# A change to a kernel

A Trainium2 kernel in Tile. Each change is traced through the code before it is run; then its result is given, and at the end why.

## The inputs

From the reference program:

~~~python
D_MODEL = 1024
BATCH = 1
SEQ = 256
DEPTH = 1
A_HEADS = 8
A_KV_HEADS = 2
A_HEAD_DIM = 64
IDX_HEADS = 8
IDX_DIM = 64
TOPK_MAX = 256
B_HEADS = 8
B_HEAD_DIM = 64
A_WIDTH = A_HEADS * A_HEAD_DIM
B_WIDTH = B_HEADS * B_HEAD_DIM
MIX_WIDTH = A_WIDTH + B_WIDTH
A_KV_WIDTH = A_KV_HEADS * A_HEAD_DIM
IDX_Q_WIDTH = IDX_HEADS * IDX_DIM
IN_SPLITS = (A_WIDTH, A_KV_WIDTH, A_KV_WIDTH, IDX_Q_WIDTH, IDX_DIM, IDX_HEADS,
             B_WIDTH, B_WIDTH, B_WIDTH, B_HEADS)
IN_COLS = sum(IN_SPLITS)
Q_BLOCK = 128
N_GROUPS = 4
EXPERTS_PER_GROUP = 8
N_EXPERTS = N_GROUPS * EXPERTS_PER_GROUP
TOPK_EXPERT = 2
D_FF_EXPERT = D_MODEL // 4
N_MOD = 6
EPS = 1e-6
HG_HEADS = 4
HG_KDIM = 128
HG_VDIM = 128
HG_WIDTH = HG_HEADS * HG_KDIM
CHUNK = 32
LRU_WIDTH = 512
LRU_BLOCKS = 8
LRU_BLOCK_DIM = LRU_WIDTH // LRU_BLOCKS
CONV_WIDTH = 4
LRU_C = 8.0
D_MIX = HG_WIDTH + LRU_WIDTH
D_IN = 4 * HG_WIDTH + 2 * LRU_WIDTH
D_FF = -(-8 * D_MODEL // (3 * 256)) * 256
def setup_inputs(seed=0):
    out = dict(first_inputs(seed))
    for name, value in second_inputs(seed + 1).items():
        if name != "x":
            out[name + "_2"] = value
    return out
def setup_inputs(seed=0):
    import zlib
    import numpy as np
    out = dict(_drawn_inputs(seed))
    spreads = {}
    factors = {'g_mix': 2.753,
     'g_out_a': 8.0,
     'g_out_b': 8.0,
     'g_ffn': 7.174,
     'b_group': 8.0,
     'b_router': 8.0,
     'g_final': 15.637,
     'mix_norm_w_2': 3.579,
     'hg_norm_w_2': 24.143,
     'lru_ba_2': 55.975,
     'lru_bx_2': 40.81,
     'ffn_norm_w_2': 13.013,
     'final_norm_w_2': 7.468,
     'conv_b_2': 5.985}
    for name, (base, spread) in spreads.items():
        noise = np.random.default_rng([zlib.crc32(name.encode()), seed]).standard_normal(out[name].shape)
        drawn = base * np.exp(spread * noise) if base else spread * noise
        out[name] = __import__('jax').numpy.asarray(drawn.astype(out[name].dtype))
    for name, factor in factors.items():
        out[name] = (out[name] * factor).astype(out[name].dtype)
    return out
~~~

## The kernel

This version passes the check below. Parts that the changes do not touch are left out, as marked.

~~~python
from contextlib import ExitStack
import concourse.bass as bass
import concourse.tile as tile
from concourse import mybir
from concourse._compat import with_exitstack
FT = mybir.dt.float32
FR = mybir.dt.float32r
BF = mybir.dt.bfloat16
I32 = mybir.dt.int32
AF = mybir.ActivationFunctionType
OP = mybir.AluOpType
AX = mybir.AxisListType
PSUM = bass.MemoryType.PSUM
T = 256
D = 1024
EPS = 1e-6
NEG = -(2.0 ** 100)
GONE = -3.0e38
# ... lines 19 to 30 stand in the diff
    pe, act, dve, pool = nc.tensor, nc.scalar, nc.vector, nc.gpsimd
    def dram(name, off, ap):
        a = A[name]
        return bass.AP(tensor=a.tensor, offset=a.offset + off, ap=ap)
    const = ctx.enter_context(tc.tile_pool(name="const", bufs=1))
    raw = ctx.enter_context(tc.tile_pool(name="raw", bufs=RAW1))
    ps = ctx.enter_context(tc.tile_pool(name="ps", bufs=8, space=PSUM))
    small = ctx.enter_context(tc.tile_pool(name="small", bufs=2))
    def bank(shape, name):
        return ps.tile(shape, FT, name=name, tag="bank")
    RAW = 2048
    trickle = []
    def load(name, shape, *src):
        n = 1
        for s in shape:
            n *= s
        t = raw.tile([128, RAW], FT, name=name, tag="raw")
        v = t[:, :n]
        if len(shape) == 2:
            v = v.rearrange("p (a b) -> p a b", a=shape[0])
        for i, s_ in enumerate(src):
            n = shape[0] // len(src)
            tc.keep_in_program_order(nc.sync.dma_start(v[:, n * i:n * i + n] if len(src) > 1 else v, s_))
        for _ in range(2):
            if trickle:
                dst, src_ = trickle.pop(0)
                tc.keep_in_program_order(nc.sync.dma_start(dst, src_))
# ... lines 58 to 62 left out
    def held(ins):
        if holding:
            tc.keep_in_program_order(ins)
# ... lines 66 to 68 left out
    def hilo(hi, lo, src, eng=dve):
        held(act.activation(hi, src, AF.Copy))
        held(eng.tensor_tensor(lo, src, f32(hi), op=OP.subtract))
    def split(src, name, n, eng=dve):
        hi = spl.tile([128, 1024], FR, name=name + "h", tag="hi")[:, :n]
        lo = spl.tile([128, 1024], FR, name=name + "l", tag="lo")[:, :n]
        hilo(hi, lo, src, eng)
        return hi, lo
    def held_pe(ins):
        if len(holding) > 1:
            tc.keep_in_program_order(ins)
    def mm(o, lhsT, rhs, start, stop):
        held_pe(pe.matmul(o, lhsT, rhs, start=start, stop=stop, skip_group_check=True))
    def warm(n):
        if n:
            p = bank([128, 128], "p_warm")
            for _ in range(n):
                tc.keep_in_program_order(
                    pe.matmul(p, ident, ones, start=True, stop=True, skip_group_check=True))
# ... lines 88 to 94 left out
    act.dma_start(bcol, dram("b_ada", 0, [[8, 128], [D, 6], [1, 8]]))
# ... lines 96 to 98 left out
    def ada_piece(v):
        w = wada.setdefault(v, [])
        q = len(w)
        w.append(load(f"wada{v}_{q}", (2, D), dram("w_ada", 2 * q * 6 * D + v * D,
                                                   [[8 * 6 * D, 128], [6 * D, 2], [1, D]])))
    WIN = 2896
    def win_load(c0, n):
        return [load_cols(f"win{c0}_{k}", "w_in", WIN, c0, n, 4 * k, 4) for k in range(2)]
    xt = const.tile([128, 2, D], FT, name="xt")
    modrow = const.tile([128, 2, D], FT, name="modrow")
# ... lines 109 to 111 left out
    raw2 = pr2.enter_context(tc.tile_pool(name="raw2", bufs=RING.count(2)))
# ... lines 113 to 115 left out
    a0 = p1.enter_context(tc.tile_pool(name="a0", bufs=1, side="right"))
# ... lines 117 to 125 left out
    for _ in range(4):
        ada_piece(0)
    tc.keep_in_program_order(nc.sync.dma_start(xt, dram("x", 0, [[D, 128], [128 * D, 2], [1, D]])))
    for _ in range(4):
        ada_piece(1)
    def small_load(dst, src):
        trickle.append((dst, src))
# ... lines 133 to 152 left out
    small_load(wst[:, 1:5], dram("w_router", 0, [[64, 128], [8 * D, 4], [1, 64]]))
# ... lines 154 to 156 left out
    for half in range(2):
        small_load(modrow[32 * half:32 * half + 1, 0, 0:512],
                          dram("b_ada", 2 * D + 512 * half, [[D, 1], [1, 512]]))
    small_load(modrow[0:1, 1], dram("b_ada", 5 * D, [[D, 1], [1, D]]))
# ... lines 161 to 169 left out
    for name in 'bq bq bk 2 2 bk bv bv 3 5 aq kv 2 2 3 3 aq 3 5 5 5 4 4 4 4'.split():
        if name == "kv":
            w_kv = load_cols("wkv", "w_in", WIN, 512, 256, 0, 8)
        elif name in COLS:
            c0, n = COLS[name]
            k = len(later[name])
            later[name].append(load_cols(f"win{c0}_{k}", "w_in", WIN, c0, n, 4 * k, 4))
        else:
            ada_piece(int(name))
    wo = []
    def wob_load():
        for i in range(2):
            wo.append(load(f"wob{i}", (2, D), dram("w_out", (512 + 256 * i) * D,
                                                  [[D, 128], [128 * D, 2], [1, D]])))
    ORDER = [[4 * q + c for c in range(4)] for q in range(NEXP // 4)]
    loads = [(e, k) for u in ORDER for k in "gud" for e in u]
    W, last = {}, []
    def load_experts(n):
        for _ in range(n):
            if not loads:
                return
            i = len(W)
# ... lines 192 to 198 stand in the diff
            if k == "d" and e in ORDER[-1]:
                last.append((v, name, e))
                if len(last) == 4:
                    for o, w in LAST:
                        for v_, n_, e_ in last:
                            tc.keep_in_program_order(
                                nc.sync.dma_start(v_[:, :, o:o + w],
                                                  dram(n_, e_ * D * 256 + o, [[2048, 128], [D, 2], [1, w]])))
            else:
                tc.keep_in_program_order(
                    nc.sync.dma_start(v, dram(name, e * D * 256, [[2048, 128], [shape[1], shape[0]], [1, shape[1]]])))
            W[e, k] = v
    def woa_load():
        for i in range(2):
            w = raw.tile([128, RAW], FT, name=f"woa{i}", tag="raw")
            v = w[:, :2048].rearrange("p (a b) -> p a b", a=2)
            for g in range(2):
                tc.keep_in_program_order(
                    nc.sync.dma_start(v[64 * g:64 * g + 64],
                                      dram("w_out", (g * 256 + 2 * i * 64) * D, [[D, 64], [64 * D, 2], [1, D]])))
            wo.append(v)
    ident = const.tile([128, 128], FT, name="ident")
    pool.memset(ident, 1.0)
    pool.affine_select(ident, ident, pattern=[[-1, 128]], base=0, channel_multiplier=1,
                       compare_op=OP.is_equal, fill=0.0)
    ident_b = const.tile([128, 128], BF, name="ident_b")
    dve.tensor_copy(ident_b, ident)
# ... lines 226 to 235 left out
    for o in range(2):
        dve.tensor_copy(dup[:, 64 * o:64 * o + 64], ident[:80, 0:64])
    maskb = a1.tile([128, 128], BF, name="maskb")
# ... lines 239 to 241 left out
    negsel = a1.tile([128, 8, 128], BF, name="negsel")
# ... lines 243 to 249 left out
    ali = a1.tile([128, 8, T], BF, name="ali")
# ... lines 251 to 254 left out
    trib = const.tile([128, 128], BF, name="trib")
# ... lines 256 to 258 left out
    oneb = const.tile([128, 128], BF, name="oneb")
# ... lines 260 to 267 left out
    cs = const.tile([128, 8], FT, name="cs")
    dve.tensor_mul(cs, sg, c8)
    csr = a1.tile([128, 8, 32], FT, name="csr")
    dve.tensor_copy(csr, cs[:, :, None].to_broadcast([128, 8, 32]))
    modcol = const.tile([128, 4, 8], FT, name="modcol")
    def ada(v):
# ... lines 274 to 286 left out
        if row:
            m = modrow[:, v // 3]
            dve.tensor_tensor(part, p, m[:, 0:512], op=OP.add)
            for half in range(2):
                p = bank([128, 512], "p_row")
                mm(p, selh[:, half, :], part, True, True)
                act.activation(m[:, 512 * half:512 * half + 512], p, AF.Copy)
        else:
            act.activation(part, p, AF.Copy)
# ... lines 296 to 301 left out
    def gate_row():
        m = modrow[:, 1]
        for q in range(4):
            for jj in range(2):
                w = wada[5][q][:, jj]
                act.activation(w, w, AF.Copy, scale=cs[:, 2 * q + jj:2 * q + jj + 1])
                pool.tensor_tensor(m, m, w, op=OP.add)
            yield
    def gate_row_end():
        m = modrow[:, 1]
        b = [bank([128, 512], "p_row") for _ in range(2)]
        for half in range(2):
            mm(b[half], ones, m[:, 512 * half:512 * half + 512], True, True)
        for half in range(2):
            act.activation(m[:, 512 * half:512 * half + 512], b[half], AF.Copy)
# ... lines 317 to 321 left out
    def rstd_of(ssq, n, name, post=None):
        t = small.tile(list(ssq.shape), FT, name=name + "s", tag="ns")
        held(act.activation(t, ssq, AF.Sqrt, bias=epsc[:, 0:1], scale=1.0 / n))
        r = post if post is not None else small.tile(list(ssq.shape), FT, name=name + "r", tag="nr")
        dve.reciprocal(r, t)
        return r
    def sumsq(src, name, junk):
        s = small.tile([128, 1], FT, name=name)
        act.activation(junk, src, AF.Square, accum_out=s)
        return s
    def transpose_block(src, banks, t):
        for j in range(8):
            pe.transpose(banks[j // 2][:, j % 2, t * 128:t * 128 + 128], src[:, j::8], ident)
    def transposes(src, by_column=False):
        out_ = [bank([128, 2, T], "p_tr") for _ in range(4)]
        if by_column:
            for j in range(8):
                for t in range(2):
                    pe.transpose(out_[j // 2][:, j % 2, t * 128:t * 128 + 128], src[:, t, j::8], ident)
        else:
            for t in range(2):
                transpose_block(src[:, t], out_, t)
        return out_
    def scaled(banks, scale, bias, hi, lo, keep):
        for j in range(8):
            p = banks[j // 2][:, j % 2]
            sc = scale[:, j:j + 1]
            if bias is None:
                act.activation(hi[:, j], p, AF.Copy, scale=sc)
                dve.scalar_tensor_tensor(lo[:, j], p, sc, f32(hi[:, j]), op0=OP.mult, op1=OP.subtract)
            else:
# ... lines 353 to 355 left out
                (dve if j % 2 else pool).tensor_tensor(lo[:, j], full, f32(hi[:, j]), op=OP.subtract)
    xn = prob1.rearrange("p (t a) b -> p t (a b)", t=2)
    g0, g1 = ada(0), ada(1)
    for _ in g0:
        pass
    for t in range(2):
        r = rstd_of(sumsq(xt[:, t], "ss", xn[:, t]), D, "rs")
        dve.tensor_scalar(xn[:, t], xt[:, t], r, None, op0=OP.mult)
    next(g1)
    xTb = [bank([128, 2, T], "p_tr") for _ in range(4)]
# ... lines 366 to 368 left out
    for _ in g1:
# ... lines 370 to 383 left out
    cumR = a1.tile([128, T], BF, name="cumR")
# ... lines 385 to 389 left out
    def proj_fm(w, dst, scale, perm=False):
        banks = []
        for jp in range(4):
            def cut(jp=jp):
                src = w[jp // 2][:, 2 * (jp % 2):2 * (jp % 2) + 2, :]
                if not perm:
                    return split(src.rearrange("p a b -> p (a b)"), "wi", 1024)
                hi = spl.tile([128, 1024], FR, name="wih", tag="hi")
                lo = spl.tile([128, 1024], FR, name="wil", tag="lo")
                for jj in range(2):
                    v = [x[:, jj * 512:jj * 512 + 512].rearrange("p (r g d) -> p r g d", r=4, g=2)
                         for x in (hi, lo)]
                    hilo(v[0], v[1], src[:, jj].rearrange("p (g r d) -> p r g d", g=2, r=4))
                return hi, lo
            def prod(hi, lo, jp=jp):
                if jp == 0:
                    banks.extend(bank([128, 2, T], "p_w") for _ in range(2))
# ... lines 407 to 412 left out
                if jp == 3:
                    for b in range(2):
                        act.activation(dst[:, 2 * b:2 * b + 2], banks[b], AF.Copy, scale=scale)
            yield cut, prod
    def proj_ik():
# ... lines 418 to 423 left out
        def prod(hi, lo):
# ... lines 425 to 427 left out
            act.activation(ikw, p, AF.Copy)
        yield cut, prod
    def proj_bv():
        pvb = []
        for jp in range(4):
# ... lines 433 to 435 left out
            def prod(hi, lo, jp=jp):
                if jp == 0:
                    pvb.extend(bank([128, 512], "p_bv") for _ in range(2))
# ... lines 439 to 444 left out
                if jp == 3:
                    for t in range(2):
                        act.activation(bv[:, t], pvb[t], AF.Copy)
            yield cut, prod
    def proj_kv():
        pk = []
        for jq in range(2):
            def cut(jq=jq):
                return split(w_kv[:, 4 * jq:4 * jq + 4, :].rearrange("p a b -> p (a b)"), "wkv", 1024)
            def prod(hi, lo, jq=jq):
# ... lines 455 to 461 left out
                if jq == 1:
                    act.activation(akv, pk[0], AF.Copy)
            yield cut, prod
    trb, add_outs = [], []
    def turn_x(t):
        b = [bank([128, 4, 128], "p_tr") for _ in range(2)]
        for j in range(8):
            held_pe(pe.transpose(b[j // 4][:, j % 4], xt[:, t, j::8], ident))
# ... lines 470 to 478 left out
    def proj_out(part_, oh, ol, rs):
        acc, kept = [], []
        for r in range(4):
            def cut(r=r):
                return split(wo[2 * part_ + r // 2][:, r % 2], "wo", 1024)
            def prod(hi, lo, r=r):
                if r == 0:
                    acc.extend([bank([128, 512], "p_wo") for _ in range(2)] for _ in range(2))
# ... lines 487 to 513 left out
    def forget():
        p = bank([128, T], "p_dup")
        mm(p, dup, ikw, True, True)
        act.activation(ikT, p, AF.Copy)
        p = bank([128, 2, 80], "p_iwt")
        for t in range(2):
            pe.transpose(p[:, t], ikw[:, t * 128:t * 128 + 128], ident[:80, :80])
# ... lines 521 to 530 left out
        dve.scalar_tensor_tensor(lf, z, 0.0, na, op0=OP.min, op1=OP.subtract)
        yield
        p = bank([8, T], "p_lft")
        for t in range(2):
            pe.transpose(p[:, t * 128:t * 128 + 128], lf[:, t], ident)
# ... lines 536 to 539 left out
        dve.tensor_tensor(rest, cum, cumR[0:8], op=OP.subtract)
        dve.tensor_copy(cumR[32:40], rest)
        dve.tensor_tensor(cumR[64:72], rest, cumR[32:40], op=OP.subtract)
        yield
        p = bank([128, 2, 8], "p_cq")
        for t in range(2):
            pe.transpose(p[:, t], cum[:, t * 128:t * 128 + 128], ident[:8, :8])
# ... lines 547 to 549 left out
    def indexer(t):
# ... lines 551 to 557 left out
        rl = prob1 if t else a0.tile([128, 8, n], FT, name="rl", tag="P0")
        banks = [bank([128, hpb, n], "p_dot") for _ in range(nb)]
# ... lines 560 to 584 left out
        sb = a1.tile([128, n], BF, name=f"selb{t}")
# ... lines 586 to 588 left out
    def attn(kind, t):
# ... lines 590 to 593 left out
        if kind == "a" and t == 0:
            p = bank([128, 2, 128], "p_av")
            for t_ in range(2):
                pe.transpose(p[:, t_], akv[:, 1, t_ * 128:t_ * 128 + 128], ident)
            dve.tensor_copy(av, p)
        banks = [bank([128, hpb, n], "p_sc") for _ in range(nb)]
        for k in range(4):
            for o in range(2):
# ... lines 602 to 604 left out
                if kind == "a":
                    mm(d, aqT[rs_, k, ts], akv[rs_, 0, 0:n], True, False)
                    mm(d, ident_b, ali[:, i, T - n:], False, False)
                    mm(d, ident_b, sel[t], False, True)
                else:
                    mm(d, bqT[rs_, k, ts], bkT[rs_, k, 0:n], True, False)
                    mm(d, negsel[:, 2 * k + o], cumR[:, 0:n], False, False)
                    mm(d[:, ts], ident_b, maskb, False, True)
        P = prob1 if t else a0.tile([128, 8, n], FT, name=kind + "P", tag="P0")
# ... lines 614 to 617 left out
        for i, b in enumerate(banks):
            s = slice(i * hpb, (i + 1) * hpb)
            dve.tensor_reduce(mx[:, s], b, axis=AX.X, op=OP.max)
            if kind == "a":
                dve.tensor_scalar(bias[:, s], mx[:, s], -1.0, None, op0=OP.mult)
            else:
                s_ = cumq[:, t].rearrange("p o k -> p (o k)")[:, s]
                dve.tensor_tensor(mx[:, s], mx[:, s], s_, op=OP.add)
                dve.tensor_tensor(bias[:, s], s_, mx[:, s], op=OP.subtract)
            for k in range(hpb):
                h = i * hpb + k
                act.activation(P[:, h], b[:, k], AF.Exp, bias=bias[:, h:h + 1], accum_out=sm[:, h:h + 1])
            if t == 0 or i % 2:
                yield
        for g in range(2):
            g4 = slice(4 * g, 4 * g + 4)
            dve.reciprocal(rc[:, g4], sm[:, g4])
            dve.tensor_tensor(P[:, g4], P[:, g4], rc[:, g4, None].to_broadcast([128, 4, n]), op=OP.mult)
            yield
        PT = a1.tile([128, t + 1, 8, 128], FT, name=kind + "PT", tag="PT", bufs=1)
        for g in range(2):
            for kb in range(t + 1):
                b = bank([128, 4, 128], "p_pt")
                for i in range(4):
                    pe.transpose(b[:, i], P[:, 4 * g + i, kb * 128:kb * 128 + 128], ident)
                if kb or g:
                    act.activation(PT[:, kb, 4 * g:4 * g + 4], b, AF.Copy)
# ... lines 645 to 679 left out
    def tick(n):
# ... lines 681 to 687 left out
        for _ in range(n):
# ... lines 689 to 706 left out
    st = proj_fm(w_iq, iqT, 1.0)
# ... lines 708 to 711 left out
    def loads1():
        wob_load()
        woa_load()
        load_experts(len(RING) - RING.count(3))
        yield
    def turn_rows():
        p_rows = bank([128, 64], "p_rows")
        pe.transpose(p_rows, rows, ident[:64, :64])
# ... lines 720 to 728 left out
    def router_weights():
# ... lines 730 to 739 left out
        mm(p, rbb, ident[:36, :36], True, True)
# ... lines 741 to 744 left out
    work = {"i": st, "k": proj_ik(), "q": proj_fm(w_bq, bqT, 0.125), "b": proj_fm(w_bk, bkT, 1.0), "v": proj_bv(),
            "a": proj_fm(w_aq, aqT, 0.125, perm=True), "n": proj_kv(), "o": proj_out(0, obT, obL, rsb),
            "F": forget(), "X": indexer(1), "Y": indexer(0), "B": attn("b", 0), "C": attn("b", 1),
            "D": attn("a", 0), "E": attn("a", 1), "2": ada(2), "3": ada(3), "4": ada(4), "5": gate_row(),
            "G": gate_out(0), "H": gate_out(1), "T": turn_rows(), "W": loads1(), "R": rstd_b(), "S": rstd_a(),
            "Z": router_weights()}
    p_ = None
    for c in "iiqikqqFqXFXbbYYbbvY5TXXF22XY25XY5v5vYXYXv2BWBa2aaBYBnGB3BC33CCCC3BCanB3C!CR4D4D4D4E4DDDEoEHoEoDEoDEEESZpppp":
        if c == "!":
            flush()
        elif c == "p":
            if p_ is None:
                p_ = proj_out(1, *oa, rsa)
            main([next(p_)], 0)
        elif c.islower():
            main([next(work[c])], 0)
        else:
            next(work[c])
    assert all(next(g, None) is None for g in work.values())
    assert next(p_, None) is None
    flush()
    oaT, oaL = oa
    rbr = const_["rbr"]
# ... lines 768 to 773 stand in the diff
    iota1 = m1.tile([128, 2 * SLOTS], FT, name="iota1")
    pool.iota(iota1, pattern=[[1, 2 * SLOTS]], base=1, channel_multiplier=0,
              allow_small_or_imprecise_dtypes=True)
    gone = m1.tile([128, 2, NEXP], FT, name="gone", tag="gone")
    selb = m1.tile([128, 2, NEXP], BF, name="selb")
    pos1 = m1.tile([128, 2, NEXP], FT, name="pos1")
    rs2 = m1.tile([128, 2], FT, name="rs2")
    ss2 = m1.tile([128, 2, 2], FT, name="ss2")
    q2 = m1.tile([128, 2], FT, name="q2")
    gmx = m1.tile([128, 2], FT, name="gmx")
# ... lines 784 to 794 stand in the diff
    def square(t, half):
        held(act.activation(xn2[:, t, halves[half]], xt[:, t, halves[half]], AF.Square,
                            accum_out=ss2[:, t, half:half + 1]))
    def rstd(t, step):
        if step == 0:
            held(dve.tensor_scalar(q2[:, t:t + 1], ss2[:, t, 0:1], 1.0 / D, EPS, op0=OP.mult, op1=OP.add))
            held(act.activation(ss2[:, t, 1:2], ss2[:, t, 1:2], AF.Sqrt, bias=q2[:, t:t + 1], scale=1.0 / D))
        else:
            held(dve.reciprocal(rs2[:, t:t + 1], ss2[:, t, 1:2]))
    def normed(t):
        held(act.activation(xn2[:, t], xt[:, t], AF.Copy, scale=rs2[:, t:t + 1]))
    def turned(t, half):
        if half:
            held(act.activation(xh[t][1], trb[t][1], AF.Copy))
        else:
            held(dve.tensor_copy(xh[t][0], trb[t][0]))
    def logits(t):
        lgb[t] = bank([128, 36], "p_lg")
        for j in range(8):
            mm(lgb[t], xh[t][j // 4][:, j % 4], wr[:, j], j == 0, j == 7)
    def groups(t):
        l_ = lg[:, t]
        m_, f_, c_, d_ = gmx[:, t:t + 1], gfi[:, t:t + 1], gsel[:, t, 0], gsel[:, t, 1]
        held(dve.scalar_tensor_tensor(l_, lgb[t], rs2[:, t:t + 1], rbr, op0=OP.mult, op1=OP.add))
        held(dve.tensor_reduce(m_, l_[:, 0:4], axis=AX.X, op=OP.max))
        held(dve.scalar_tensor_tensor(c_, l_[:, 0:4], m_, rev, op0=OP.is_equal, op1=OP.mult))
        held(dve.tensor_reduce(f_, c_, axis=AX.X, op=OP.max))
        held(dve.tensor_scalar(d_, c_, f_, -2.0e38, op0=OP.not_equal, op1=OP.mult))
    def experts(t):
        held(dve.tensor_tensor(le32[:, t].rearrange("p (g e) -> p g e", g=4),
                               lg[:, t, 4:36].rearrange("p (g e) -> p g e", g=4),
                               gsel[:, t, 1, :, None].to_broadcast([128, 4, 8]), op=OP.add))
        held(dve.max(top[:, t], le32[:, t]))
        held(dve.tensor_copy(top2[:, t, 0:2], top[:, t, 0:2]))
        held(dve.match_replace(gone[:, t], top2[:, t], le32[:, t], GONE))
        held(dve.tensor_scalar(selb[:, t], gone[:, t], GONE, None, op0=OP.is_equal))
    def rank(t):
        if t:
            mm(pos_[:, 1], oneb, selb[:, 0], False, False)
        mm(pos_[:, t], trib, selb[:, t], t == 0, True)
    def places(t):
# ... lines 836 to 848 stand in the diff
    rstd(0, 0)
    rstd(0, 1)
    add_out(1, 0)
    turned(0, 0)
    normed(0)
    turned(0, 1)
    add_out(1, 1)
    logits(0)
    trb.append(turn_x(1))
    square(1, 0)
    square(1, 1)
    rstd(1, 0)
    groups(0)
    turned(1, 0)
    turned(1, 1)
    rstd(1, 1)
    normed(1)
    warm(5)
    logits(1)
    experts(0)
    rank(0)
    warm(3)
    places(0)
    gather_t(0)
    warm(2)
    groups(1)
    experts(1)
    rank(1)
    places(1)
    warm(0)
    gather_t(1)
# ... lines 880 to 897 stand in the diff
                j = 4 * jq + jj
                if jj % 2:
                    act.activation(xg[:, j], b[:, jj], AF.Identity, bias=bf_[:, j:j + 1], scale=af[:, j:j + 1])
                else:
                    dve.tensor_scalar(xg[:, j], b[:, jj], af[:, j:j + 1], bf_[:, j:j + 1],
# ... lines 903 to 908 stand in the diff
    counts = m1.tile([128, 2, NEXP], FT, name="counts", tag="gone")[:, 0]
    dve.tensor_copy(counts, p)
    nv = m1.tile([128, 2, 2], FT, name="nv")
    dve.tensor_scalar(nv[:, 0], gmx, -1.0, None, op0=OP.mult)
    dve.tensor_scalar(nv[:, 1], top[:, :, 0], -1.0, None, op0=OP.mult)
    pg = m1.tile([128, 2], FT, name="pg")
    w1 = m1.tile([128, 2], FT, name="w1")
    comb = le32
    for t in range(2):
        act.activation(gsel[:, t, 0], lg[:, t, 0:4], AF.Exp, bias=nv[:, 0, t:t + 1], accum_out=pg[:, t:t + 1])
        act.activation(w1[:, t:t + 1], top[:, t, 1:2], AF.Exp, bias=nv[:, 1, t:t + 1])
        act.activation(comb[:, t], le32[:, t], AF.Exp, bias=nv[:, 1, t:t + 1])
    dve.tensor_scalar(w1, w1, 1.0, None, op0=OP.add)
    dve.tensor_tensor(w1, w1, pg, op=OP.mult)
# ... lines 923 to 928 stand in the diff
    dve.tensor_tensor(top1[:, nu:nu + 1], top1[:, 0:1], top1[:, nu - 1:nu], op=OP.max)
    dve.tensor_scalar(top1[:, nu:nu + 1], top1[:, nu:nu + 1], float(SLOTS), None, op0=OP.add)
    dve.tensor_reduce(top1[:, nu + 1:nu + 2], top1[:, 1:nu + 1], axis=AX.X, op=OP.max)
    cnti = m1.tile([128, nu + 2], I32, name="cnti")
    dve.tensor_copy(cnti, top1)
    class Unit:
        pass
    def gate_up(st, k):
        if k == "g":
            st.b = bank([128, 512], "p_gu")
        o = 0 if k == "g" else 256
        for j in range(8):
            for c, e in enumerate(st.es):
                s0 = SLOTS * c
                mm(st.b[SLOTS * c:SLOTS * c + SLOTS, o:o + 256], XG[st.u][:, j, s0:s0 + SLOTS], W[e, k][:, j],
                   j == 0 and o == 0, j == 7)
    def slots(st):
# ... lines 946 to 964 stand in the diff
        b = bank([128, 2, 128], "p_at")
        for f in range(2):
            pe.transpose(b[:, f, :st.n], st.s[:st.n, f::2], ident[:st.n, :st.n])
        st.aT = m1.tile([128, 2, 128], FT, name="aT", tag="aT", bufs=2)
        act.activation(st.aT[:, :, :st.n], b[:, :, :st.n], AF.Copy)
    def down(st, pieces=HALVES):
        for o, w in pieces:
            hs = slice(o, o + w)
            b = bank([128, 512], "p_dn")[:, :w]
            for f in range(2):
                for c, e in enumerate(st.es):
                    cs_ = slice(SLOTS * c, SLOTS * c + SLOTS)
                    mm(b[cs_], st.aT[:, f, cs_], W[e, "d"][:, f, hs], f == 0, f == 1)
            yf = m1.tile([128, 512], FT, name="yf", tag="yf", bufs=YF)[:st.n, :w]
            held(dve.scalar_tensor_tensor(yf, b[:st.n], st.cs[:st.n], modrow[:st.n, 1, hs], op0=OP.mult, op1=OP.mult))
            st.y[o] = yf
    def scatter(st, pieces=HALVES):
        for o, w in pieces:
            for t in range(2):
                hs = slice(o, o + w)
                b = bank([128, 512], "p_sc")[:, :w]
                mm(b, st.PT[:st.n, t], st.y[o], True, True)
                held(dve.tensor_add(xt[:, t, hs], xt[:, t, hs], b))
    def fallback():
        rv = nc.values_load(cnti[0:1, nu + 1:nu + 2])
        with tc.If(rv > 2 * SLOTS):
            over = m1.tile([128, 2, NEXP], FT, name="over", tag="gone")
            for cap, es in ((1, slice(0, 4)), (2, slice(4, NEXP - 4)), (1, slice(NEXP - 4, NEXP))):
                dve.scalar_tensor_tensor(over[:, :, es], pos1[:, :, es], float(cap * SLOTS), comb[:, :, es],
# ... lines 994 to 1004 stand in the diff
            def quarter(name, e, i, n):
                w = m1.tile([128, 512], FT, name="f_w", tag="yf", bufs=YF).rearrange("p (a b) -> p a b", b=n)
                pool.dma_start(w, dram(name, e * D * 256 + i * 512, [[2048, 128], [n, 512 // n], [1, n]]))
                return w
            for e in range(NEXP):
                b = [bank([128, 512], "f_gu") for _ in range(2)]
                for name, o in (("w_gate", 0), ("w_up", 256)):
                    for i in range(4):
                        w = quarter(name, e, i, 256)
                        for t in range(2):
                            for jj in range(2):
                                j = 2 * i + jj
                                mm(b[t][:, o:o + 256], h2f[j][:, t * 128:t * 128 + 128], w[:, jj],
                                   j == 0 and o == 0, j == 7)
                aT = []
                for t in range(2):
                    s_ = m1.tile([128, 512], FT, name="f_s", tag="yf", bufs=YF)[:, :256]
                    act.activation(s_, b[t][:, 0:256], AF.Silu)
                    dve.scalar_tensor_tensor(s_, s_, over[:, t, e:e + 1], b[t][:, 256:512],
                                             op0=OP.mult, op1=OP.mult)
                    p = bank([128, 2, 128], "f_t")
                    for f in range(2):
                        pe.transpose(p[:, f], s_[:, f::2], ident)
                    aT.append(m1.tile([128, 2, 128], FT, name="f_a", tag="aT", bufs=2))
                    act.activation(aT[t], p, AF.Copy)
                p = [[bank([128, 512], "f_d") for _ in range(2)] for _ in range(2)]
# ... lines 1031 to 1035 left out
                for t in range(2):
                    for half in range(2):
                        hs = slice(half * 512, half * 512 + 512)
                        y_ = m1.tile([128, 512], FT, name="f_y", tag="yf", bufs=YF)
                        dve.tensor_mul(y_, p[t][half], modrow[:, 1, hs])
                        dve.tensor_add(xt[:, t, hs], xt[:, t, hs], y_)
    def norm_row(i, n):
        for half in range(2):
            s = slice(half * 512, half * 512 + 512)
            tc.keep_in_program_order(
                pool.dma_start(modrow[0:1, i, s], dram(n, 512 * half, [[D, 1], [1, 512]])))
# ... lines 1047 to 1049 left out
            act.activation(modrow[:, i, s], p, AF.Copy)
            yield
    def constants2():
# ... lines 1053 to 1056 left out
        dve.tensor_tensor(le[:, 0], lb0, lm, op=OP.subtract)
        dve.tensor_tensor(le[:, 1], lb1, lm, op=OP.subtract)
# ... lines 1059 to 1087 left out
    def prepare(u):
        es = ORDER[u]
        onehot(u, pos1[:, :, es[0]:es[0] + 4], iota1[:, 0:SLOTS])
        gather(u)
    def branch(st):
        rv = nc.values_load(cnti[0:1, st.u:st.u + 1])
        with tc.If(rv > SLOTS):
            x = Unit()
            x.u, x.es, x.n, x.y = NEXP + st.u, st.es, st.n, {}
            onehot(x.u, pos1[:, :, st.es[0]:st.es[0] + 4], iota1[:, SLOTS:])
            gather(x.u)
            gate_up(x, "g")
            gate_up(x, "u")
            silu(x)
            slots(x)
            turn(x)
            down(x)
            scatter(x)
    units = []
    for u, es in enumerate(ORDER):
        st = Unit()
# ... lines 1109 to 1132 stand in the diff
                pool.dma_start(gr[8 * i:8 * i + 8], dram(n, 0, [[128, 8], [1, 128]]))
        if k == 2:
            lb, oml, sp8 = constants2()
            p = bank([128, 24], "p_gg")
            pe.transpose(p, gr, ident[:24, :24])
            gcols = const.tile([128, 24], FT, name="gcols")
            dve.tensor_copy(gcols, p)
            gg = const.tile([128, 8], FT, name="gg")
            dve.tensor_mul(gg, gcols[:, 0:8], gcols[:, 8:16])
            nr = norm_row(0, "g_final")
        if 2 <= k <= 5:
            next(nr)
    pr2.close()
    spl = ctx.enter_context(tc.tile_pool(name="spl3", bufs=3, reuse_waits="tile"))
    xp = ctx.enter_context(tc.tile_pool(name="xp", bufs=2, reuse_waits="tile"))
    s2s = small.tile([128, 2], FT, name="s2s")
    s1s = small.tile([128, 2], FT, name="s1s")
    q = const.tile([128, 2], FT, name="q")
    r12 = const.tile([128, 2], FT, name="r12")
    Xh = xp.tile([128, 8, T], FR, name="Xh", tag="X")
    Xl = xp.tile([128, 8, T], FR, name="Xl", tag="X")
    tc.keep_in_program_order(act.activation(small.tile([128, 1], FT, name="nt"), epsc[:, 0:1], AF.Sqrt))
    def features(src, js, g):
        for j0 in js[::2]:
            n = min(2, js[-1] + 1 - j0)
            p = bank([128, 2, T], "p_tr")
            for t in range(2):
                for j in range(j0, j0 + n):
                    held_pe(pe.transpose(p[:, j - j0, t * 128:t * 128 + 128], src[:, t, 128 * j:128 * j + 128], ident))
            for j in range(j0, j0 + n):
                held(act.activation(Xh[:, j], p[:, j - j0], AF.Copy, scale=g[:, j:j + 1]))
                held(dve.scalar_tensor_tensor(Xl[:, j], p[:, j - j0], g[:, j:j + 1], f32(Xh[:, j]),
                                              op0=OP.mult, op1=OP.subtract))
    def w2_load(c0):
        w = []
        for k in range(2):
            n = 2 if c0 == 512 and k == 0 else 1
            src = [dram("w_in_2", (4 * k + 4 * i // n) * 128 * 3072 + c0,
                        [[3072, 128], [128 * 3072, 4 // n], [1, 512]]) for i in range(n)]
            w.append(load(f"w2_{c0}_{k}", (4, 512), *src))
# ... lines 1173 to 1177 left out
    def fm2(w, done, on_pool=()):
        banks = []
        for jp in range(4):
            def prod(hi, lo, jp=jp):
                if jp == 0:
                    banks.extend(bank([128, 2, T], "p_w2") for _ in range(2))
# ... lines 1184 to 1192 left out
    st = fm2(w_f, lambda b: fbanks.extend(b), (0,1,))
# ... lines 1194 to 1209 left out
    b1 = p3.enter_context(tc.tile_pool(name="b1", bufs=1, reuse_waits="tile"))
    wo2 = {i: load(f"wo2_{i}", (2, D), dram("w_out_2", 256 * i * D, [[D, 128], [128 * D, 2], [1, D]]))
           for i in (2, 3, 0, 1)}
    DFF = 2816
    wffn = []
    for fg in range(11):
        src = [[2 * DFF, 128], [128 * 2 * DFF, 8], [1, 256]]
        wffn.append((load(f"wgt{fg}", (8, 256), dram("w_gate_up_2", 256 * fg, src)),
                     load(f"wup{fg}", (8, 256), dram("w_gate_up_2", DFF + 256 * fg, src)),
                     load(f"wdn{fg}", (2, D), dram("w_down_2", 256 * fg * D, [[D, 128], [128 * D, 2], [1, D]]))))
    def tm2(w, done, on_pool=()):
        banks = []
        for jp in range(4):
            def prod(hi, lo, jp=jp):
                if jp == 0:
                    banks.extend(bank([128, 512], "p_w2") for _ in range(2))
# ... lines 1226 to 1251 left out
    def decay():
# ... lines 1253 to 1273 left out
        dve.tensor_tensor(ks.rearrange("p h (c s) -> p (h c) s", s=32),
                          b3[:, :, 31:32].to_broadcast([128, 32, 32]), b3, op=OP.subtract)
# ... lines 1276 to 1288 left out
    def after_v(banks):
        for t in range(2):
            act.activation(v_[:, t], banks[t], AF.Copy, scale=r12[:, t:t + 1])
    scT = b1.tile([128, 2, 4, 128], FT, name="scT")
    kst = b1.tile([128, 2, 4, 128], FT, name="kst")
    def chunks():
# ... lines 1295 to 1298 left out
        for t in range(2):
            ts = slice(t * 128, t * 128 + 128)
            b = bank([128, 4, 128], "p_ks")
            for h in range(4):
                pe.transpose(b[:, h], ks[:, h, ts], ident)
            act.activation(kst[:, t], b, AF.Copy)
# ... lines 1305 to 1387 left out
    def hg_out():
        qd, sg2 = HG["qd"], HG["sg"]
        for t in range(2):
# ... lines 1391 to 1403 left out
            dve.tensor_reduce(s4, o_, axis=AX.X, op=OP.add)
# ... lines 1405 to 1411 left out
        for t in range(2):
            ts = slice(t * 128, t * 128 + 128)
            b = bank([128, 4, 128], "p_ot")
            for h in range(4):
                pe.transpose(b[:, h], HG["og", t][:, h], ident)
            ot = b1.tile([128, 4, 128], FT, name="ot", tag="tm", bufs=3)
            act.activation(ot, b, AF.Copy, scale=col("hg_norm_w_2"))
# ... lines 1419 to 1422 left out
    def out2():
# ... lines 1424 to 1436 left out
        for n_, c in enumerate((4, 5, 6, 7, 0, 1, 2, 3)):
            def prod(hi, lo, n_=n_, c=c):
                if n_ == 0:
                    acc.extend([bank([128, 512], "p_acc") for _ in range(2)] for _ in range(2))
# ... lines 1441 to 1452 left out
    def gate_up2(fg):
        banks = []
        n_ = 0
        for jq in range(2):
            for k in range(2):
                def prod(hi, lo, jq=jq, k=k, n_=n_):
                    if n_ == 0:
                        banks.extend(bank([128, 2, T], "p_gu") for _ in range(2))
# ... lines 1461 to 1466 left out
                    if n_ == 3:
                        for fi in range(2):
                            sl = b1.tile([128, T], FT, name="sl2", tag="sl2", bufs=2)
                            dve.tensor_tensor(sl, banks[fi][:, 0], rB5, op=OP.mult)
                            act.activation(sl, sl, AF.Silu)
                            dve.tensor_tensor(sl, sl, banks[fi][:, 1], op=OP.mult)
                            a_ = b1.tile([128, 2, T], FR, name="a_", tag="tm", bufs=3)
                            hilo(a_[:, 0], a_[:, 1], sl)
# ... lines 1475 to 1479 left out
    def down2(fg):
        for fi in range(2):
            def prod(hi, lo, fi=fi):
                f = 2 * fg + fi
                if f == 0:
                    acc2.extend([bank([128, 512], "p_acc") for _ in range(2)] for _ in range(2))
# ... lines 1486 to 1493 left out
    def over_tokens(r, rB=None):
        d = b1.tile([128, 2, 128], FT, name="diag", tag="tm", bufs=3)
        for t in range(2):
            dve.tensor_scalar(d[:, t], ident, r[:, t:t + 1], None, op0=OP.mult)
# ... lines 1498 to 1501 left out
        held(act.activation(rB, p, AF.Copy))
# ... lines 1503 to 1505 left out
    def stats():
# ... lines 1507 to 1514 left out
        act.activation(q, q, AF.Sqrt, bias=epsc[:, 1:2], scale=1.0 / D)
        act.activation(r1, s1s, AF.Sqrt, bias=epsc[:, 0:1], scale=1.0 / D)
# ... lines 1517 to 1545 left out
    work = {"f": st, "q": fm2(w_q, after_q), "x": fm2(w_x, after_x), "l": fm2(w_lg, after_lg),
            "v": tm2(w_v, after_v), "g": tm2(w_g, after_g), "w": out2(),
            "S": stats(), "D": decay(), "L": lru(), "C": chunks(), "O": lru_out(), "H": hg_out(),
# ... lines 1549 to 1555 left out
    assert all(next(g, None) is None for g in work.values())
    Xh = xp.tile([128, 8, T], FR, name="Xh", tag="X")
    Xl = xp.tile([128, 8, T], FR, name="Xl", tag="X")
# ... lines 1559 to 1561 left out
    def stats5():
        jk = b1.tile([128, 7, 512], FT, name="jk", tag="SS").rearrange("p a b -> p (a b)")
        for t in range(2):
            act.activation(jk[:, t * D:t * D + D], xt[:, t], AF.Square, accum_out=q[:, t:t + 1])
            yield
        act.activation(q, q, AF.Sqrt, bias=epsc[:, 0:1], scale=1.0 / D)
# ... lines 1568 to 1570 left out
    st = gate_up2(0)
# ... lines 1572 to 1595 left out
    tc.keep_in_program_order(act.activation(small.tile([128, 1], FT, name="nt"), epsc[:, 0:1], AF.Sqrt))
# ... lines 1597 to 1602 left out
    def rstd(t):
        held(dve.tensor_scalar(q[:, t:t + 1], ss[:, t, 0:1], 1.0 / D, EPS, op0=OP.mult, op1=OP.add))
        r = ss[:, t, 1:2]
        held(act.activation(r, r, AF.Sqrt, bias=q[:, t:t + 1], scale=1.0 / D))
# ... lines 1607 to 1609 left out
    def times_r(t, half):
        held(act.activation(og_[:, t, half], og_[:, t, half], AF.Copy, scale=ss[:, t, 1:2]))
    def store(t, half, eng):
        tc.keep_in_program_order(eng.dma_start(
            bass.AP(tensor=out.tensor, offset=out.offset + t * 128 * D + half * 512, ap=[[D, 128], [1, 512]]),
# ... lines 1615 to 1638 left out
def kernel(**inputs):
# ... lines 1640 to 1645 left out
    for name in _INS:
        a = np.ascontiguousarray(inputs[name])
        arrays[f"in_{name}_dram"] = a
        A[name] = nc.dram_tensor(f"in_{name}_dram", a.shape, mybir.dt.from_np(a.dtype),
                                 kind="ExternalInput").ap()
    out = nc.dram_tensor("out_0_dram", (1, T, D), FT, kind="ExternalOutput").ap()
# ... lines 1652 to 1655 left out
~~~

## The check

Each version is built for the chip and then run in the instruction-level simulator with its race detector on. The run must end, and the outputs must be finite and agree with the reference within bounds. A version can fail by a data race, a semaphore race, a deadlock, NaN or inf, wrong values, a read of memory that it has not written, or a refusal by the build. The simulator fills memory that was never written with NaN and refuses most reads of bytes that still belong to an earlier tile. Tile gives a tile its slot at its first write; tiles of one tag take their slots in the order in which the code first writes them, while other ready work may be reordered; a deadlock over slots is found when the kernel is built.

## Change 1, to the kernel above

~~~diff
--- before.py
+++ after.py
@@ -19,12 +19,11 @@
 SLOTS = 32
 NEXP = 32
 YF = 2
-XGB = 1
+XGB = 2
 RAW1 = 11
 HALVES = ((0, 512), (512, 512))
 LAST = ((0,512),(512,384),(896,128))
-RING = [1, 1, 2, 2, 1, 1, 1, 1, 1, 2, 1, 1, 2, 2, 1, 1, 3, 3, 3, 3, 3, 3]
-RING2 = [1, 1, 2, 2, 1, 1, 1, 1, 1, 2, 1, 1, 2, 2, 1, 1, 3, 3, 3, 3, 3, 3]
+RING = [1, 1, 2, 2, 1, 1, 1, 1, 1, 2, 1, 1, 2, 2, 1, 1, 3, 3, 3, 3, 3]
 @with_exitstack
 def tile_block(ctx: ExitStack, tc: tile.TileContext, A, out):
     nc = tc.nc
@@ -192,7 +191,7 @@
             e, k = loads.pop(0)
             name = {"g": "w_gate", "u": "w_up", "d": "w_down"}[k]
             shape = (2, D) if k == "d" else (8, 256)
-            n = RING[i] if i < len(RING) else RING2[(i - len(RING)) % len(RING2)]
+            n = RING[i % len(RING)]
             pool_, tag = (raw, "raw") if n == 1 else (raw2, "raw2") if n == 2 else (raw3, "raw3")
             t = pool_.tile([128, RAW], FT, name=f"e{k}", tag=tag)
             v = t.rearrange("p (a b) -> p a b", a=shape[0])
@@ -768,6 +767,7 @@
     p1.close()
     m1 = p2.enter_context(tc.tile_pool(name="m1", bufs=1, side="right", reuse_waits="tile"))
     raw3 = p2.enter_context(tc.tile_pool(name="raw3", bufs=RING.count(3), side="right", reuse_waits="tile"))
+    xn2 = raw3.tile([128, RAW], FT, name="xn2", tag="raw3").rearrange("p (t d) -> p t d", t=2)
     load_experts(RING.count(3))
     lg = m1.tile([128, 2, 36], FT, name="lg")
     le32 = m1.tile([128, 2, NEXP], FT, name="le32", tag="le32")
@@ -784,11 +784,11 @@
     gsel = m1.tile([128, 2, 2, 4], FT, name="gsel")
     gfi = m1.tile([128, 2], FT, name="gfi")
     top = m1.tile([128, 2, 8], FT, name="top")
-    xn2 = m1.tile([128, 2, D], FT, name="xn2", tag="xn2")
+    xn3 = m1.tile([128, 3, 2, 8, 128], BF, name="xn3")
     xh = [m1.tile([128, 8, 128], FT, name="h2", tag="xg", bufs=XGB).rearrange("p (a j) n -> p a j n", a=2),
           [m1.tile([128, 4, 128], FT, name="h2", tag="yf", bufs=YF) for _ in range(2)]]
     xh[0] = [xh[0][:, 0], xh[0][:, 1]]
-    P0 = m1.tile([128, 2, 4, SLOTS], FT, name="Pq", tag="Pq", bufs=2)
+    P0 = m1.tile([128, 2, 4, SLOTS], FT, name="P0", tag="sl")
     pos_ = bank([128, 2, NEXP], "p_pos")
     halves = [slice(0, 512), slice(512, 1024)]
     lgb = [None, None]
@@ -836,13 +836,22 @@
         held(dve.scalar_tensor_tensor(pos1[:, t], pos_[:, t], 1.0, selb[:, t], op0=OP.add, op1=OP.mult))
         held(dve.tensor_tensor(P0[:, t], iota1[:, None, 0:SLOTS].to_broadcast([128, 4, SLOTS]),
                                pos1[:, t, 0:4, None].to_broadcast([128, 4, SLOTS]), op=OP.is_equal))
-    PP, XG = {0: P0.rearrange("p t e s -> p t (e s)")}, {}
+    PP, XG = {}, {}
+    P0f = P0.rearrange("p t e s -> p t (e s)")
     xgb = [bank([128, 4, 128], "p_xg") for _ in range(2)]
     def gather_t(t):
-        gather_mm(0, xgb, t, 128)
-    def gather_mm(u, banks, t, n):
         for j in range(8):
-            mm(banks[j // 4][:, j % 4], xn2[:, t, j::8], PP[u][:, t], t == 0 and j % 4 == 0, t == 1)
+            mm(xgb[j // 4][:, j % 4], xn2[:, t, j::8], P0f[:, t], t == 0 and j % 4 == 0, t == 1)
+    def gather_mm(u, banks, t):
+        for j in range(8):
+            for i in range(3):
+                mm(banks[j // 4][:, j % 4], xn3[:, i, t, j], PP[u][:, t],
+                   t == 0 and j % 4 == 0 and i == 0, t == 1 and i == 2)
+    def cut3(src, parts):
+        act.activation(parts[0], src, AF.Copy)
+        dve.tensor_tensor(src, src, parts[0], op=OP.subtract)
+        act.activation(parts[1], src, AF.Copy)
+        dve.tensor_tensor(parts[2], src, parts[1], op=OP.subtract)
     holding += [True, True]
     square(0, 0)
     square(0, 1)
@@ -880,18 +889,18 @@
     del holding[:]
     def onehot(u, pos, slot):
         n = pos.shape[2]
-        P = m1.tile([128, 2, 4, SLOTS], FT, name="Pq", tag="Pq", bufs=2)[:, :, 0:n]
+        P = m1.tile([128, 2, 4, SLOTS], BF, name="Pq", tag="Pq", bufs=2)[:, :, 0:n]
         for t in range(2):
             dve.tensor_tensor(P[:, t], slot[:, None, :].to_broadcast([128, n, SLOTS]),
                               pos[:, t, :, None].to_broadcast([128, n, SLOTS]), op=OP.is_equal)
         PP[u] = P.rearrange("p t e s -> p t (e s)")
     def gather(u, banks=None):
-        n = PP[u].shape[2]
+        n = 4 * SLOTS
         xg = m1.tile([128, 8, 128], FT, name="xg", tag="xg", bufs=XGB)[:, :, 0:n]
         if not banks:
             banks = [bank([128, 4, 128], "p_xg")[:, :, 0:n] for _ in range(2)]
             for t in range(2):
-                gather_mm(u, banks, t, n)
+                gather_mm(u, banks, t)
         for jq in range(2):
             b = banks[jq]
             for jj in range(4):
@@ -903,6 +912,9 @@
                                       op0=OP.mult, op1=OP.add)
         XG[u] = xg
     gather(0, xgb)
+    onehot(0, pos1[:, :, 0:4], iota1[:, 0:SLOTS])
+    for t in range(2):
+        cut3(xn2[:, t].rearrange("p (n j) -> p j n", j=8), [xn3[:, i, t] for i in range(3)])
     p = bank([128, NEXP], "p_cnt")
     mm(p, oneb, selb[:, 0], True, False)
     mm(p, oneb, selb[:, 1], False, True)
@@ -923,6 +935,12 @@
     dve.reciprocal(w1, w1)
     for t in range(2):
         dve.scalar_tensor_tensor(comb[:, t], comb[:, t], w1[:, t:t + 1], selb[:, t], op0=OP.mult, op1=OP.mult)
+    comb3 = m1.tile([128, 2, NEXP, 3], BF, name="comb3")
+    crest = m1.tile([128, 2, NEXP], FT, name="crest")
+    dve.tensor_copy(comb3[:, :, :, 0], comb)
+    dve.tensor_tensor(crest, comb, comb3[:, :, :, 0], op=OP.subtract)
+    dve.tensor_copy(comb3[:, :, :, 1], crest)
+    dve.tensor_tensor(comb3[:, :, :, 2], crest, comb3[:, :, :, 1], op=OP.subtract)
     nu = len(ORDER)
     top1 = m1.tile([128, nu + 2], FT, name="top1")
     dve.tensor_reduce(top1[:, 0:nu], counts.rearrange("p (u e) -> p u e", u=nu), axis=AX.X, op=OP.max)
@@ -946,19 +964,18 @@
         P = PP[st.u]
         b = bank([128, 2, 128], "p_pw")
         for t in range(2):
-            pe.transpose(b[:st.n, t], P[:, t], ident)
+            mm(b[:st.n, t], P[:, t], ident_b, t == 0, t == 1)
         st.PT = m1.tile([128, 2, 128], FT, name="PTs", tag="PTs", bufs=2)
         act.activation(st.PT[:st.n], b[:st.n], AF.Copy)
-        b = bank([128, 1], "p_cs")
+        b = bank([128, 3], "p_cs")
         for t in range(2):
             for c, e in enumerate(st.es):
                 s0 = SLOTS * c
-                w = comb[:, t, e:e + 1]
-                mm(b[SLOTS * c:SLOTS * c + SLOTS], P[:, t, s0:s0 + SLOTS], w, t == 0, t == 1)
+                mm(b[SLOTS * c:SLOTS * c + SLOTS], P[:, t, s0:s0 + SLOTS], comb3[:, t, e], t == 0, t == 1)
         st.cs = m1.tile([128, 1], FT, name="cslot", bufs=2)
-        dve.tensor_copy(st.cs[:st.n], b[:st.n])
+        dve.tensor_reduce(st.cs[:st.n], b[:st.n], axis=AX.X, op=OP.add)
     def silu(st):
-        st.s = m1.tile([128, 256], FT, name="sl")
+        st.s = m1.tile([128, 256], FT, name="sl", tag="sl")
         act.activation(st.s[:st.n], st.b[:st.n, 0:256], AF.Silu)
         dve.tensor_tensor(st.s[:st.n], st.s[:st.n], st.b[:st.n, 256:512], op=OP.mult)
     def turn(st):
@@ -994,11 +1011,12 @@
                                          op0=OP.is_gt, op1=OP.mult)
             banks = [bank([128, 2, T], "p_tr") for _ in range(4)]
             for t in range(2):
-                transpose_block(xn2[:, t], banks, t)
-            h2f = m1.tile([128, 4, T], FT, name="f_h", tag="xg", bufs=XGB)
-            h2f = [h2f[:, j] for j in range(4)]
-            for tag in ("Pq", "PTs"):
-                h2f += [m1.tile([128, T], FT, name="f_h", tag=tag, bufs=2) for _ in range(2)]
+                for j in range(8):
+                    for i in range(3):
+                        mm(banks[j // 2][:, j % 2, t * 128:t * 128 + 128], xn3[:, i, t, j], ident_b,
+                           t == 0 and j % 2 == 0 and i == 0, t == 1 and i == 2)
+            h2f = [m1.tile([128, 4, T], FT, name="f_h", tag="xg", bufs=XGB) for _ in range(2)]
+            h2f = [h[:, j] for h in h2f for j in range(4)]
             for j in range(8):
                 dve.tensor_scalar(h2f[j], banks[j // 2][:, j % 2], af[:, j:j + 1], bf_[:, j:j + 1],
                                   op0=OP.mult, op1=OP.add)
@@ -1109,24 +1127,31 @@
         st.u, st.es, st.n, st.y = u, es, SLOTS * len(es), {}
         units.append(st)
     for k, st in enumerate(units):
+        free = 0 < k < nu - 1
+        n = len(st.es)
         gate_up(st, "g")
-        load_experts(len(st.es))
+        if not free:
+            load_experts(n)
         gate_up(st, "u")
-        load_experts(len(st.es))
+        if not free:
+            load_experts(n)
         silu(st)
         if k == 0:
             gate_row_end()
+        if k == 3:
+            fallback()
+        if k < nu - 1:
+            prepare(k + 1)
         slots(st)
         turn(st)
-        if 0 < k < nu - 1:
-            branch(st)
         if st is not units[-1]:
             down(st)
-            load_experts(len(st.es))
+            if not free:
+                load_experts(n)
             scatter(st)
-            if k == 0:
-                fallback()
-            prepare(k + 1)
+            if free:
+                branch(st)
+                load_experts(3 * n)
         if k == 0:
             gr = modrow[0:24, 0, 0:128]
             for i, n in enumerate(("g_final", "mix_norm_w_2", "ffn_norm_w_2")):
~~~

### Trace

1. Hunks in order.
- Constants: `XGB` 1→2. `RING` loses its last 3, so it has 21 entries, and `RING2` is removed.
- `load_experts`: the pool comes from `RING[i % len(RING)]`.
- Setup: `xn2` moves from `m1` to pool `raw3`, tag `raw3`, and is created ahead of `load_experts(RING.count(3))`.
- `m1`: `xn3` (BF, three parts) is added, and `P0` goes to tag `sl`.
- `gather_t` multiplies `xn2` by `P0f`. `gather_mm` multiplies `xn3` parts by bf16 `PP`. `cut3` is new.
- `onehot` gives BF, and `gather` takes a fixed n=128. After `gather(0, xgb)` come `onehot(0, ...)` and two `cut3` calls.
- `comb3` and `crest` split the combine weights. `slots` uses matmuls in place of transposes, and a reduce over 3 columns.
- Fallback rebuilds from `xn3`, and `f_h` tiles take tag `xg`.
- Unit loop: `prepare` is earlier, `fallback` runs at k==3, `branch` comes after `scatter`, and loads are grouped.

2. RING count. The new list is 16 entries of 1 and 2, then `3, 3, 3, 3, 3`. So `RING.count(3)` = 5, and `raw3` has `bufs=RING.count(3)` = 5 slots. `loads1` issues `len(RING) - RING.count(3)` = 16 loads, i = 0..15, none of kind 3. `load_experts(5)` then issues i = 16..20, all with n == 3, hence all five in `raw3`.

3. Question: how many tiles want `raw3` in the first lap? Five expert tiles plus `xn2` make six, for five slots. In the kernel before the change there were six loads for six slots, and `xn2` lay in `m1`. One of the six must therefore wait for another's release, and which one waits depends on first-write order.

4. First writes. `xn2 = raw3.tile(...)` stands ahead of `load_experts`, but the call writes nothing, and a slot is given at the first write. The first writes of the loads are the `nc.sync.dma_start(v, ...)` inside `load_experts(RING.count(3))`. The first write of `xn2` is `act.activation(xn2[:, t, halves[half]], ..., AF.Square, ...)` in `square(0, 0)`, issued after `holding += [True, True]`, well below. Lines 774 to 836 are printed or in the diff and contain no earlier write of `xn2`. Tiles of one tag are first written in code order, so i = 16..20 take the five slots and `xn2` is sixth.

5. Who frees a slot? `loads` goes by unit, then g, u, d, with 12 loads per unit. i = 12..15 are unit 1's g, i = 16..19 are `W[4..7, "u"]`, and i = 20 is `W[4, "d"]`. Their readers are `gate_up(st, "u")` and `down(st)` of unit k = 1. No other reader of these tiles is printed, and unit 0 reads only i = 0..11. So the earliest release is after unit 1's `gate_up(st, "u")`.

6. What does unit 1's `gate_up` need? It reads `XG[st.u]` with u = 1, made by `prepare(1)`. That runs `gather(1)`, then `gather_mm`, which reads `xn3[:, i, t, j]`. `xn3` is written by `cut3(xn2[:, t]...)`, and `xn2` is written by `normed(t)`, after `square(t, ...)`. The same chain also passes through `pos1`, which depends on `rs2` and hence on `square`. So `square(0, 0)` waits for a slot that only unit 1's matmuls can free, and those matmuls wait for data derived from `square(0, 0)`. That is a closed cycle.

7. Could it open? If the slot were given at the `tile()` call, `xn2` would take slot 0, and load i = 20 would wait until `cut3` releases `xn2`. Unit 0 does not need load i = 20, so that order would run. But slots go at first write, which excludes this reading. Could the scheduler hoist `square(0, 0)` over the fifth load? Tiles of one tag are written in code order, so no. Could a load be shut out of `raw3`? `pool_, tag = ... (raw3, "raw3")` covers every n of 3. The cycle stands.

8. Remaining places. Space per partition: `xn3` 3·2·8·128·2 = 12288 bytes added, `xg` +4096, `comb3` 384, `crest` 256. Against that, `xn2` leaves `m1` −8192, `raw3` −8192, `Pq` −1024, and `P0` shares `sl`. The total falls.

9. PSUM groups. In `slots`, `mm(b[:st.n, t], P[:, t], ident_b, t == 0, t == 1)` starts only once. The Trainium skill's PSUM page says a start clears bits over the whole bank in the written quadrants and that a later matmul overwrites where bits are clear, so t = 1's columns are overwritten rather than summed. The `gather_mm` flags follow the same pattern: start at j % 4 == 0, t == 0, i == 0; each other column's first write finds a clear bit and overwrites, and the later writes add. The fallback does likewise with j % 2.

10. Operands. bf16 pairs are matched in each new matmul: `P` with `ident_b`, `P` with `comb3`, `xn3` with `PP`, and `xn3` with `ident_b` in the fallback. `P0f` and `xn2` are both float32. `cut3` subtracts in place on `xn2` after `gather(0, xgb)` was issued, and Tile orders that write after the matmul reads.

11. Tag laps. `Pq` has bufs 2. At iteration k, `prepare(k + 1)` is issued with PP[k] live, which makes two. A branch tile takes PP[k]'s slot after `slots`. The next prepare finds PP[k+1] live and the branch tile released, so a free slot exists. `xg` with 2: h2, XG[0], and XG[1] after h2's readers. `sl`: P0's readers precede `silu` of unit 0. All close.

12. Loads in the loop. After k = 0, 33 are issued, and unit 1 needs 24. k = 1 brings 45 against 36. Order and supply hold, so nothing here fails earlier.

13. Weighing. Steps 4 to 6 give a slot cycle that holds on every schedule keeping code order of first writes, and it is met when the kernel is built, before values or races matter. The other places closed. The remaining doubt is whether the slot order could let `xn2` in before the fifth load, and the stated rule says it cannot. The forecast is a deadlock over the `raw3` slots found at build.

Verdict before the run: it deadlocks (chance of passing: 10 in 100).

### Result

The version deadlocked.

~~~text
DeadlockException: Deadlock detected!
Tile xn2_1840 (needed by I-1873, InstActivation from kernel.py::796) is waiting for a slot of tag 'raw3' of pool 'raw3' (bufs=5); all of that tag's slots are held by ed_1849, eu_1841, eu_1843, eu_1845, eu_1847.
Tile ed_2062 (needed by I-2063, InstDMACopy from kernel.py::208) is waiting for a slot of tag 'raw' of pool 'raw' (bufs=11); all of that tag's slots are held by ed_1045, ed_1049, ed_1051, eg_1029, eg_1031, eg_1057, eg_1059, eu_1037, eu_1039, eu_1041, eu_1043.
If the tiles on a line above must be live at the same time, raise bufs= for their tag or give some of them another tag.
  line 1677, in kernel: with tile.TileContext(nc) as tc:
~~~

## Trying a fix

Steps 4 to 6 found this: `xn2_1840` is sixth for the five `raw3` slots, held by `eu_1841`, `eu_1843`, `eu_1845`, `eu_1847` and `ed_1849`. The repair issues `ed_1849`, load i = 20, after `xn2`; `ed_2062`, waiting in `raw`, is downstream.

~~~diff
--- before.py
+++ after.py
@@ -769,5 +769,5 @@
     raw3 = p2.enter_context(tc.tile_pool(name="raw3", bufs=RING.count(3), side="right", reuse_waits="tile"))
     xn2 = raw3.tile([128, RAW], FT, name="xn2", tag="raw3").rearrange("p (t d) -> p t d", t=2)
-    load_experts(RING.count(3))
+    load_experts(RING.count(3) - 1)
     lg = m1.tile([128, 2, 36], FT, name="lg")
     le32 = m1.tile([128, 2, NEXP], FT, name="le32", tag="le32")
@@ -916,4 +916,5 @@
     for t in range(2):
         cut3(xn2[:, t].rearrange("p (n j) -> p j n", j=8), [xn3[:, i, t] for i in range(3)])
+    load_experts(1)
     p = bank([128, NEXP], "p_cnt")
     mm(p, oneb, selb[:, 0], True, False)
~~~

Loads 16 to 19 and `xn2` fill the five slots. Load 20 follows `cut3`, the last use of `xn2`, and unit 1 alone needs it. The count is again 21 before the loop, so each later load i reuses the slot of load i - 21, whose unit has read it. Slot sizes do not change. The risk is a numeric or ordering fault in the new bf16 paths that the deadlock hid; the printed flags and shapes look sound. Chance of passing: 85 in 100.

The patched version passed the check.

The run confirms that the patch cures the fault: the version builds and ends with values within bounds in the simulator; it was not run on a chip. Five `raw3` slots and the bf16 parts stay. Given up is an early load 20, issued after both `cut3` calls, though with five slots it would wait for `xn2` wherever it stood behind it. No run tested a hunk alone. The repair did not have to take this form: the message also names a larger `bufs=` or another tag, and neither was tried.

## Why change 1 failed

The rule that decides the case was given with the check: a tile gets its slot at its first write, and tiles of one tag are first written in code order. Before the change only expert loads are seen to use the six `raw3` slots, the first six of them found one each, and `xn2` had its own place in `m1`, so no load could keep `square` from starting.

On a chip. The build stops while the instructions are being ordered, so no program exists and nothing reaches a chip.

The trace in hindsight. The forecast was right, and step 4 decided it. One statement in step 5 is false: "No other reader of these tiles is printed". `branch` sets `x.es` to `st.es` and calls `gate_up(x, "u")` and `down(x)`, so it reads unit 1's tiles too. That only puts their release later, and the cycle stands.

The deadlock settles the doubt of steps 7 and 13: the five loads took their slots ahead of `xn2`, although its `tile()` call stands above them. Steps 8 and 11 hold in the patched version, which builds with `Pq` and `xg` at two buffers each.

To carry over. When a tile is moved under a tag whose slots other tiles can fill, find the tile's first write, not its `tile()` call. If the others are written first and take every slot, check that at least one of them can be released without data derived from that tile.
